# A change to a kernel

A Trainium2 kernel in raw Bass. Each change is traced through the code before it is run; then its result is given, and at the end why.

## The inputs

From the reference program:

~~~python
D_MODEL = 1024
BATCH = 1
SEQ = 256
DEPTH = 2
HEAD_DIM = 64
N_HEADS_A = 8
N_HEADS_B = 8
N_KV_B = 2
GQA_GROUP = N_HEADS_B // N_KV_B
DILATED_BRANCHES = ((128, 1), (512, 4), (2048, 16))
SWA_WINDOW = 128
BLK = 128
ROPE_THETA = 10000.0
D_FF = 3584
N_EXPERTS = 8
TOP_K = 2
RMS_EPS = 1e-5
WIDTH_A = N_HEADS_A * HEAD_DIM
WIDTH_B = N_HEADS_B * HEAD_DIM
KV_WIDTH_B = N_KV_B * HEAD_DIM
MIX_WIDTH = WIDTH_A + WIDTH_B
IN_SIZES = (WIDTH_A, WIDTH_A, WIDTH_A, WIDTH_B, KV_WIDTH_B, KV_WIDTH_B)
IN_WIDTH = sum(IN_SIZES)
IN_SPLITS = tuple(int(c) for c in np.cumsum(IN_SIZES)[:-1])
N_DENSE = (DEPTH + 1) // 2
N_MOE = DEPTH // 2
DEPTH_2 = 1
CTX_LEN = 256
GRID_W = 64
N_HEADS = 8
D_ATTN = N_HEADS * 2 * HEAD_DIM
D_HYENA = D_MODEL
SHORT_CONV = 3
FILTER_EMB = 33
FILTER_ORDER = 64
DECAY_TARGET = 1e-2
FAST_DECAY_PCT = 0.3
SLOW_DECAY_PCT = 1.5
D_FF_2 = 2816
Q_BLOCK = 128
N_MOD = 9
N_PROJ = 3 * D_HYENA + 3 * D_ATTN + 2 * D_MODEL
EPS = 1e-6
_drawn_inputs = setup_inputs
def setup_inputs(seed=0):
    out = dict(first_inputs(seed))
    for name, value in second_inputs(seed + 1).items():
        if name != "x":
            out[name + "_2"] = value
    return out
def setup_inputs(seed=0):
    import zlib
    import numpy as np
    out = dict(_drawn_inputs(seed))
    spreads = {}
    factors = {'mix_norm_a': 3.757,
     'mix_norm_b': 3.913,
     'sinks': 4.783,
     'ffn_norm': 3.191,
     'final_norm': 2.795,
     'b_ada_2': 3.733,
     'norm_g_2': 4.8,
     'hy_conv_b_2': 36.881,
     'filt_b1_2': 4.479,
     'filt_b2_2': 4.377,
     'filt_b3_2': 3.135,
     'filt_freq_2': 8.0,
     'lambda_k1_2': 24.632,
     'subln_g_2': 64.0,
     'lambda_q2_2': 3.835,
     'lambda_k2_2': 6.613}
    for name, (base, spread) in spreads.items():
        noise = np.random.default_rng([zlib.crc32(name.encode()), seed]).standard_normal(out[name].shape)
        drawn = base * np.exp(spread * noise) if base else spread * noise
        out[name] = jnp.asarray(drawn.astype(out[name].dtype))
    for name, factor in factors.items():
        out[name] = (out[name] * factor).astype(out[name].dtype)
    return out
~~~

## The kernel

This version passes the check below. Parts that the changes do not touch are left out, as marked.

~~~python
import math
from contextlib import ExitStack
import numpy as np
import concourse.bass as bass
from concourse import mybir
F32 = mybir.dt.float32
F32R = mybir.dt.float32r
I32 = mybir.dt.int32
U32 = mybir.dt.uint32
ALU = mybir.AluOpType
ACT = mybir.ActivationFunctionType
X = mybir.AxisListType.X
P = 128
SEQ = 256
D = 1024
KC = D // P
TILES = SEQ // P
HD = 64
# ... lines 19 to 23 left out
BW = 512
FB = 256
NB1 = FF // FB
NB2 = FF2 // FB
NADA = 9 * D // BW
SCALE = HD ** -0.5
# ... lines 30 to 36 left out
def shape_constants():
    L = SEQ
# ... lines 39 to 61 left out
    half = HD // 2
# ... lines 63 to 67 left out
    ss = np.stack([-s, s], 2).reshape(L, HD)
# ... lines 69 to 71 left out
    tt = t[:, None]
# ... lines 73 to 109 left out
def build(nc, t, out, AT1, N1, AT2, N2):
    ctx = ExitStack()
    with ctx:
        def sb(name, shape, dt=F32):
            return ctx.enter_context(nc.sbuf_tensor(name, shape, dt))
        def sem(name):
            return ctx.enter_context(nc.semaphore(name))
# ... lines 117 to 126 left out
        xn = sb("xn", [P, TILES, D])
# ... lines 128 to 133 left out
        gateG = sb("gateG", [P, 4, D])
        fnrow = sb("fnrow", [P, D])
# ... lines 136 to 146 left out
        ss = sb("ss", [P, 4])
        std = sb("std", [P, 4])
        rr = sb("rr", [P, 4])
# ... lines 150 to 163 left out
        with nc.sbuf_tensor("xs", [P, 2, KC, SEQ], F32R) as xs:
# ... lines 165 to 170 left out
        hds = sb("hds", [P, 2, 2, FB // P, P], F32R)
# ... lines 172 to 183 left out
        S = [ar(3584, 4, 384), ar(5120, 4, 384)]
# ... lines 185 to 196 left out
        def down_home(p, b):
            return by_rows(xs[:, 0, :, :] if p["name"] == "ff0x" else hTR[:, :, :]), by_rows(ringH[:, b % 2, :, :])
# ... lines 199 to 243 left out
        ps = ctx.enter_context(nc.psum_tensor("ps", [P, 8, 512], F32))
# ... lines 245 to 252 left out
        ident_in, consts_in, vecs_in, ctx_in, rows_in, pos_in = (sem(n) for n in ("ident_in", "consts_in", "vecs_in", "ctx_in", "rows_in", "pos_in"))
        x_in = [sem(f"x_in{tt}") for tt in range(TILES)]
        c2_in, w4_in, filt_in, rope2_in = (sem(n) for n in ("c2_in", "w4_in", "filt_in", "rope2_in"))
        A_full = [[sem(f"A_full{s}{h}") for h in range(2)] for s in range(2)]
        B_full = [sem(f"B_full{s}") for s in range(2)]
        A_lo_free = sem("A_lo_free")
        tile_done = sem("tile_done")
        vt_done, vt_copied, c_silu = sem("vt_done"), sem("vt_copied"), sem("c_silu")
        row_copied, spread, spread_copied, gain_in, pool_step, mods_ready = (sem(n) for n in ("row_copied", "spread", "spread_copied", "gain_in", "pool_step", "mods_ready"))
        act_step, dve_step = sem("act_step"), sem("dve_step")
        ang_ready, table_ready = sem("ang_ready"), sem("table_ready")
        x_ready, x_tile, eps_ready = sem("x_ready"), sem("x_tile"), sem("eps_ready")
        pn_std, pn_xn, pn_tp, pn_hi, pn_lo = (sem(n) for n in ("pn_std", "pn_xn", "pn_tp", "pn_hi", "pn_lo"))
        nrm_std, nrm_xn, nt_tp, nt_act, nt_dve = (sem(n) for n in ("nrm_std", "nrm_xn", "nt_tp", "nt_act", "nt_dve"))
        pj_act, pj_dve = sem("pj_act"), sem("pj_dve")
        silu_done, h_ready, tp_done, hdT_ready, down_done, acc_free = (sem(n) for n in ("silu_done", "h_ready", "tp_done", "hdT_ready", "down_done", "acc_free"))
        A_high, A_split = sem("A_high"), sem("A_split")
        B_high, B_low = sem("B_high"), sem("B_low")
        hd_high = sem("hd_high")
        xs_high, xs_split, xr_high, xr_split, xg_high, xg_split = (sem(n) for n in ("xs_high", "xs_split", "xr_high", "xr_split", "xg_high", "xg_split"))
        gcol_ready = sem("gcol_ready")
        rope_ready, qt_tp, qt_act, qt_dve = (sem(n) for n in ("rope_ready", "qt_tp", "qt_act", "qt_dve"))
        sc_done, nm_ready, e_ready, p_ready = (sem(n) for n in ("sc_done", "nm_ready", "e_ready", "p_ready"))
        pt_done, pt_act, pt_dve, pv_done, o_done = (sem(n) for n in ("pt_done", "pt_act", "pt_dve", "pv_done", "o_done"))
        rt_done, rt_ready, rt_exp = sem("rt_done"), sem("rt_ready"), sem("rt_exp")
        slot_mm, most_ready, col_ready, sel_ready, selg_ready = (sem(n) for n in ("slot_mm", "most_ready", "col_ready", "sel_ready", "selg_ready"))
        gathered, xg_ready, selg_tp, selgT_ready, mixed_back, added = (sem(n) for n in ("gathered", "xg_ready", "selg_tp", "selgT_ready", "mixed_back", "added"))
        f_mm, f_arg, f_sin, f_dec, f_h = (sem(n) for n in ("f_mm", "f_arg", "f_sin", "f_dec", "f_h"))
        k_mm, k_copied, rn_mm = sem("k_mm"), sem("k_copied"), sem("rn_mm")
        z_used, ut_tp, ut_copied, u_mm, y_ready, i_mm, i_used = (sem(n) for n in ("z_used", "ut_tp", "ut_copied", "u_mm", "y_ready", "i_mm", "i_used"))
        lam_ready, sl_sq, sl_std = sem("lam_ready"), sem("sl_sq"), sem("sl_std")
        s2_mm, s2_max, s2_exp, s2_p, s2_tp, s2_pt, s2_pv, s2_o = (sem(n) for n in ("s2_mm", "s2_max", "s2_exp", "s2_p", "s2_tp", "s2_pt", "s2_pv", "s2_o"))
        gates_open = sem("gates_open")
        y_mixed = sem("y_mixed")
# ... lines 287 to 293 stand in the diff
        A_LANDED, TILES_THROUGH, landed, through = [], [], [[0, 0], [0, 0]], 0
        SPLIT = {}
        def take(nb, loads, tiles):
            nonlocal a, through
            for _ in range(nb):
# ... lines 299 to 303 left out
        def proj(name, nb, tiles=2, by="both", split=False):
            nonlocal ja, jd, q
            ph[name] = dict(a=a, nb=nb, ja=ja, jd=jd, td=through, tiles=tiles, by=by, q=q, name=name)
            q += nb if split else 0
            take(nb, 1, tiles)
            ja += {"both": nb * tiles // 2, "act": nb * tiles}.get(by, 0)
            jd += {"both": nb * tiles // 2, "dve": nb * tiles}.get(by, 0)
        def ffn(name, nb, times=1, loads=2):
# ... lines 312 to 376 left out
        def pairs(eng, nb, first=0, straight=False):
# ... lines 378 to 390 left out
        def blocks(eng, nb, body, head=1):
# ... lines 392 to 404 left out
        def ffn_count(p, T, e, i, u, tt, back=0):
            return e * (2 * p["nb"]) + i * 4 + (2 * u + (tt + 1) * (2 // T) - 2 * back + p["s"])
        def thru(p, T, e, i, u, tt, back=0):
# ... lines 408 to 420 left out
            def done(self, ins):
                ins.then_inc(self.sm, 1)
                self.n += 1
                self.eng.wait_ge(self.sm, self.n)
        block = ctx.enter_context(nc.Block())
        @block.sync
        def _(sp):
# ... lines 428 to 448 left out
            def load_ffn(p, wg, wu, wd, e=0, ring=None, also=None):
                nb = p["nb"]
                vd = wd.rearrange("(k p) n -> p k n", p=P)
                def A(n, i, u):
                    a0 = p["a"] + u
                    for h in range(2):
                        if isinstance(i, int) and i == 0 and a0 - 2 not in SPLIT:
                            half_free(a0, h)
                        else:
                            sp.wait_ge(A_split, e * (2 * nb) + i * 4 + (2 * (p["q"] + u) - 3 + h))
                        sl = slice(4 * h, 4 * h + 4)
                        sp.dma_start(ringA[:, a0 % 2, sl, 0:FB], w2d(wg)[:, sl, bass.ds(n * FB, FB)]).then_inc(A_full[a0 % 2][h], 16)
                        sp.dma_start(ringA[:, a0 % 2, sl, FB:BW], w2d(wu)[:, sl, bass.ds(n * FB, FB)]).then_inc(A_full[a0 % 2][h], 16)
                def B(n, i, u):
                    b0 = p["b"] + u
                    v = e * nb + i * 2 + (b0 - 1)
                    if started(v):
                        sp.wait_ge(B_low, v)
# ... lines 467 to 490 left out
            def load_experts(p, wg, wu, wd):
                nb = p["nb"]
                def A(e, i, u):
                    a0 = p["a"] + u
                    for h in range(2):
                        if isinstance(e, int) and isinstance(i, int) and i == 0:
                            half_free(a0, h)
                        else:
                            sp.wait_ge(A_split, e * (2 * nb) + i * 4 + (2 * (p["q"] + u) - 3 + h))
                        sl = slice(4 * h, 4 * h + 4)
                        sp.dma_start(ringA[:, a0 % 2, sl, :], w2d((wg, wu)[u](e))[:, sl, bass.ds(i * BW, BW)]).then_inc(A_full[a0 % 2][h], 16)
                def B(e, i, u):
                    n, b0 = i * 2 + u, p["b"] + u
                    v = e * nb + i * 2 + (b0 - 1)
                    if started(v):
                        sp.wait_ge(B_low, v)
# ... lines 507 to 522 left out
            rows = [("attn_norm", 16), ("ffn_norm", 16), ("mix_norm_a", 8), ("mix_norm_b", 8), ("norm_g_2", 48),
# ... lines 524 to 537 left out
            for l in range(2):
                wi = t["w_in"][l * D:(l + 1) * D, :]
                p = ph[f"in{l}"]
                for n in range(5):
                    if l or n:
                        load_A(p["a"] + n, n, wi, FB if n == 4 else BW)
                    if l == 0 and n == 1:
                        sp.dma_start(fnrow[:, :], t["final_norm"].partition_broadcast(P)).then_inc(rows_in, 16)
# ... lines 546 to 567 left out
            for n, nm in enumerate(("filt_b1_2", "filt_b2_2", "filt_b3_2", "filt_freq_2")):
# ... lines 569 to 571 left out
            sp.dma_start(xn[0:64, :, :].rearrange("p a b -> p (a b)"), t["filt_w4_2"]).then_inc(w4_in, 16)
# ... lines 573 to 576 left out
            for n, nm in enumerate(("lambda_q1_2", "lambda_k1_2", "lambda_q2_2", "lambda_k2_2")):
# ... lines 578 to 581 left out
            load_proj(ph["q2"], t["w_in_2"], 3 * D)
            load_proj(ph["kv2"], t["w_in_2"], 4 * D)
            load_proj(ph["gt2"], t["w_in_2"], 6 * D)
            load_proj(ph["dao"], t["w_da_out_2"])
            load_proj(ph["wo"], t["w_o_2"])
# ... lines 587 to 595 stand in the diff
            tr = nc.tensor.transpose
            def idle_products(n):
                for _ in range(n):
                    mm(ps[:, 0, :], ident, c1[:, 0:BW], start=True, stop=True)
            def norm(c):
                for k in range(KC):
# ... lines 602 to 606 left out
                    for tt in range(TILES):
                        last = tr(ps[:, 2 + k % 2, tt * P:(tt + 1) * P], xn[:, tt, k * P:(k + 1) * P], ident)
# ... lines 609 to 612 left out
            def turn_rows(nm, tt, hf):
                p = PN[nm]
                pe.wait_ge(pn_xn, p["xn"] + (2 * hf + tt if p["mixed"] else tt) + 1)
# ... lines 616 to 620 left out
            def project_split(p, nm, after):
                nb, T = p["nb"], p["tiles"]
# ... lines 623 to 625 left out
                for n in range(nb):
                    a0 = p["a"] + n
                    cols = FB if nb % 2 and n == nb - 1 else BW
                    for tt in range(T):
                        if n >= 2:
                            pe.wait_ge(*emptied(p, n // 2 - 1, n % 2, tt))
                        for h in range(2):
# ... lines 633 to 642 left out
                            if h == 0:
                                after(n, tt)
                        m.then_inc(tile_done, 1)
            def project(p, lhs, bank=lambda u, tt: 4 + 2 * u + tt, last_cols=BW, between=None):
                nb, T = p["nb"], p["tiles"]
# ... lines 648 to 650 left out
                for n, i, u in pairs(pe, nb, straight=not p["ja"]):
                    a0 = p["a"] + u
                    cols = last_cols if nb % 2 and isinstance(n, int) and n == nb - 1 else BW
                    for tt in range(T):
                        if not (isinstance(n, int) and n < 2):
                            pe.wait_ge(*emptied(p, i - 1, u, tt))
                        for k in range(KC):
                            if tt == 0 and k % 4 == 0:
                                pe.wait_ge(A_full[a0 % 2][k // 4], i * 16 + A_LANDED[a0])
                            m = mm(ps[:, bank(u, tt), 0:cols], lhs(tt, k), ringA[:, a0 % 2, k, 0:cols], start=k == 0, stop=k == KC - 1)
                            if tt == T - 1 and k == 3:
                                m.then_inc(A_lo_free, 1)
# ... lines 663 to 669 stand in the diff
                        for h in range(2):
                            if tt == 0:
                                pe.wait_ge(A_split, 2 * p["q"] + h + 1)
                            rows_split(rows, tt, h)
                            for k in range(4 * h, 4 * h + 4):
                                for n, (l, r) in enumerate(((0, 0), (0, 1), (1, 0))):
                                    m = mm(ps[:, tt, :], lhs(l, tt, k), As[:, h, r, k % 4, :], start=k == 0 and n == 0, stop=k == KC - 1 and n == 2)
                            if h == 1:
                                m.then_inc(tile_done, 1)
                            elif tt == 0:
                                for hf in range(2):
                                    turn_rows(rows, 1, hf)
                            else:
                                m.then_inc(A_lo_free, 1)
                def gu(i, u, h):
                    a_ = e * (2 * nb) + i * 4 + (2 * (p["q"] + u) + h + 1)
                    for tt in range(T):
# ... lines 687 to 691 left out
                        if tt == 0:
                            pe.wait_ge(A_split, a_)
                            if isinstance(i, int) and i == 0 and u == 0:
                                pe.wait_ge(xsm, ready + h)
                        for k in range(4 * h, 4 * h + 4):
                            for n, (l, r) in enumerate(((0, 0), (0, 1), (1, 0))):
                                m = mm(ps[:, bank, :], lhs(l, tt, k), As[:, h, r, k % 4, :], start=k == 0 and n == 0, stop=k == KC - 1 and n == 2)
                        if h == 1:
                            m.then_inc(tile_done, 2 // T)
                    if h == 0:
                        m.then_inc(A_lo_free, 1)
                def turn(i, u):
                    for tt in range(T):
                        pe.wait_ge(h_ready, ffn_count(p, T, e, i, u, tt))
                        v = ffn_count(p, T, e, i, u, tt, 1)
                        if started(v):
                            pe.wait_ge(hdT_ready, v)
# ... lines 709 to 714 stand in the diff
                        buf = tt if T == 2 else u
                        if first and tt == 0 and (p["f"] or not isinstance(e, int)):
                            pe.wait_ge(acc_free, e + p["f"])
                        pe.wait_ge(hdT_ready, ffn_count(p, T, e, i, u, tt))
                        if tt == 0:
                            pe.wait_ge(B_low, e * nb + i * 2 + (p["b"] + u + 1))
                        for q in range(2):
                            for n, (l, r) in enumerate(((0, 0), (0, 1), (1, 0))):
                                for half in range(2):
                                    w = Bs[:, q, r, :] if weights is None else weights[r][:, q, :]
                                    m = mm(ps[:, 4 + 2 * tt + half, :], hds[:, buf, l, q, :], w[:, half * 512:(half + 1) * 512],
                                           start=first and q == 0 and n == 0, stop=q == 1 and n == 2, skip_group_check=True)
                        m.then_inc(down_done, 2 // T)
                def body(i, u, last):
                    lead = leads and isinstance(i, int) and i == 0 and u == 0
                    prev = (i, 0) if u else (i - 1, 1)
                    if lead and rows:
# ... lines 732 to 734 left out
                    if turns_free and isinstance(i, int):
                        turns_free(2 * i + u)
                    if not lead:
                        turn(*prev)
                    gu(i, u, 1)
                    if last and drains:
# ... lines 741 to 747 stand in the diff
                        after(2 * i + u)
                blocks(pe, nb, body, head)
            moe = ph["moe"]
            def gate_or_up(e, i, u, h, T, lhs, ready, rows_split_):
                for tt in range(T):
                    bank = u if T == 1 else 2 * u + tt
                    if h == 0:
                        full, half = ffn_count(moe, 2, e, i - 1, 1, 1), ffn_count(moe, 2, e, i, 0, tt, 1)
                        if T == 2 and u == 0 and started(half):
                            pe.wait_ge(hdT_ready, half)
                        if started(full):
                            pe.wait_ge(h_ready if u else silu_done, full)
                    if tt == 0:
                        pe.wait_ge(A_split, e * (2 * NB1) + i * 4 + (2 * (moe["q"] + u) + h + 1))
                        if isinstance(i, int) and i == 0 and u == 0:
                            pe.wait_ge(rows_split_, ready + h)
                    for k in range(4 * h, 4 * h + 4):
                        for n, (l, r) in enumerate(((0, 0), (0, 1), (1, 0))):
                            m = mm(ps[:, bank, :], lhs(l, tt, k), As[:, h, r, k % 4, :], start=k == 0 and n == 0, stop=k == KC - 1 and n == 2)
                    if h == 1:
                        m.then_inc(tile_done, 2 // T)
                if h == 0:
                    m.then_inc(A_lo_free, 1)
            def turn_part(e, i, u, T, bank=2, follows=True):
                for tt in range(T):
                    pe.wait_ge(h_ready, ffn_count(moe, T, e, i, 1, tt))
                    v = ffn_count(moe, T, e, i, u, tt, 1)
                    if follows and started(v):
                        pe.wait_ge(hdT_ready, v)
# ... lines 777 to 780 left out
            def down_part(e, i, u, T, weights=None, qs=range(2)):
                first = isinstance(i, int) and i == 0 and u == 0
                for tt in range(T):
                    if first and tt == 0:
                        pe.wait_ge(acc_free, e + moe["f"])
                    pe.wait_ge(hdT_ready, ffn_count(moe, T, e, i, u, tt))
                    if tt == 0:
                        pe.wait_ge(B_low, e * NB1 + i * 2 + (moe["b"] + u + 1))
# ... lines 789 to 793 left out
                    if 1 in qs:
                        m.then_inc(down_done, 2 // T)
# ... lines 796 to 827 left out
            def expert(e):
                first, final = isinstance(e, int) and e == 0, isinstance(e, int) and e == NE - 1
                def after(n):
# ... lines 831 to 858 left out
            def spread_row(n, bank=1):
# ... lines 860 to 868 left out
                else:
                    for q, (g, who) in enumerate(GATE_OF[m]):
                        pe.wait_ge(spread_copied, units_before(n) + q)
                        mm(ps[:, bank, :], k1("pick")[:, who * P:(who + 1) * P], arow[:, n % 2, :], start=True, stop=True).then_inc(spread, 1)
# ... lines 873 to 886 left out
            def heads(l):
                def head(h):
# ... lines 889 to 892 left out
                def turn_heads(c):
# ... lines 894 to 897 left out
                    for tt in range(TILES):
                        rows = qkv[:, tt, c * P:(c + 1) * P] if c < 8 else qkv[:, tt, 1536 + (c - 8) * P:1536 + (c - 7) * P] if c < 12 else kdup[:, tt, (c - 12) * P:(c - 11) * P]
# ... lines 900 to 975 left out
            split_stream = lambda l, tt, k: xs[:, l, k, tt * P:(tt + 1) * P]
# ... lines 977 to 1168 left out
            def project_late(p, first, lhs):
                for n in range(p["nb"]):
                    G = first + n
                    for h in range(2):
# ... lines 1173 to 1175 left out
                        for tt in range(TILES):
# ... lines 1177 to 1179 left out
                            if h:
                                m.then_inc(tile_done, 1)
# ... lines 1182 to 1209 left out
            def gates_part(n):
# ... lines 1211 to 1217 left out
                if half:
                    m.then_inc(tile_done, 1)
# ... lines 1220 to 1251 left out
            for n in range(2):
                for h in range(2):
                    weights_split(p, n, h)
                    for tt in range(TILES):
# ... lines 1256 to 1258 left out
                        if h:
                            m.then_inc(tile_done, 1)
# ... lines 1261 to 1266 left out
            for n, h, tt in ((0, 0, 0), (0, 0, 1), (0, 1, 0), (1, 0, 0), (1, 1, 0), (0, 1, 1), (1, 0, 1), (1, 1, 1)):
# ... lines 1268 to 1274 left out
                if h:
                    m.then_inc(tile_done, 1)
                elif tt == TILES - 1:
                    m.then_inc(A_lo_free, 1)
                if n == 0 and h == 0 and tt == 0:
                    pe.wait_ge(y_mixed, 4)
# ... lines 1281 to 1287 stand in the diff
            ch = Chain(pool, pool_step)
            pool.wait_ge(vt_copied, 1)
            pool.wait_ge(spread_copied, units_before(16))
            for m, j in COL_OF.items():
                last = G.tensor_tensor(modT[:, j, :, :], modT[:, j, :, :], vcol[:, 2, 8 * m:8 * m + 8].unsqueeze(2).broadcast_to([P, KC, 2]), ALU.add)
# ... lines 1293 to 1301 left out
            for w, (gain, bias, rows_, fac) in enumerate(((1, 2, (0, 1), 0.5), (3, 5, (2,), 1.0), (5, 8, (3,), 0.5))):
                pool.dma_start(vec_row, t["b_ada_2"][bias * D:(bias + 1) * D].partition_broadcast(P)).then_inc(gain_in, 16)
# ... lines 1304 to 1314 left out
        def _(act):
            A = nc.scalar.activation
            ch = Chain(act, act_step)
            def squares(src, nparts, eps, dst=None):
# ... lines 1319 to 1323 left out
                A(std[:, 0:2 * nparts], ss[:, 0:2 * nparts], ACT.Sqrt, bias=epsc[eps], scale=1.0 / n).then_inc(nrm_std, 1)
            epsc = {1e-5: small[:, 500:501], 1e-6: small[:, 501:502]}
            def norm(c, wait, src, scale, bias=None, dst=None, nparts=1, eps=1e-5, parts=False):
# ... lines 1327 to 1336 left out
            def chunks(c, scale, bias, dst, parts=False):
                for k in range(0, KC, 2):
                    act.wait_ge(nt_tp, 8 * c + k + 1)
                    kw = {} if bias is None else dict(bias=bias(k))
                    A(dst[:, k, :], ps[:, 2 + k % 2, 0:SEQ], ACT.Copy if bias is None else ACT.Identity, scale=scale(k), **kw).then_inc(nt_act, 1)
# ... lines 1342 to 1352 left out
            def tile_root(j0, j1, n, eps=1e-5):
                A(std[:, j0:j1], ss[:, j0:j1], ACT.Sqrt, bias=epsc[eps], scale=1.0 / n).then_inc(pn_std, 1)
# ... lines 1355 to 1362 left out
            def late_high(p, n, h):
                a0 = p["a"] + n
                if not (p["name"] == "wo" and n == 1):
                    act.wait_ge(*((tile_done, TILES_THROUGH[a0 - 1]) if h else (A_lo_free, a0)))
# ... lines 1367 to 1372 left out
            def copy_out(p, dst, func=ACT.Copy, last_cols=BW, bank=lambda u, tt: 4 + 2 * u + tt, straight=True):
                nb, T = p["nb"], p["tiles"]
                for n, i, u in pairs(act, nb, straight=straight):
                    cols = last_cols if nb % 2 and isinstance(n, int) and n == nb - 1 else BW
                    for tt in range(0, T, 2 if p["by"] == "both" else 1):
                        act.wait_ge(tile_done, i * (2 * T) + (u * T + tt + 1 + p["td"]))
                        A(dst(tt, n, cols), ps[:, bank(u, tt), 0:cols], func).then_inc(pj_act, 1)
            def A_parts(p, e, i, u, h, fresh=False):
# ... lines 1381 to 1385 left out
                else:
                    act.wait_ge(tile_done, e * (2 * p["nb"]) + i * 4 + TILES_THROUGH[p["a"] + u - 1])
# ... lines 1388 to 1396 left out
            def feed(p, T, e=0, ahead=False, head=1, leads=True, drains=True, before=None, within=None, split_rows=None):
                nb = p["nb"]
                def hidden(i, u):
                    for tt in range(T):
                        act.wait_ge(tp_done, ffn_count(p, T, e, i, u, tt))
                        v = ffn_count(p, T, e, i, u, tt, 1)
                        if started(v):
                            act.wait_ge(down_done, v)
                        A(hds[:, tt if T == 2 else u, 0, :, :].rearrange("p a b -> p (a b)"), ps[:, 2 + tt, 0:FB], ACT.Copy).then_inc(hd_high, 2 // T)
                def body(i, u, last):
                    if before and isinstance(i, int):
                        before(2 * i + u)
                    if not (leads and isinstance(i, int) and i == 0 and u == 0):
                        hidden(*((i, 0) if u else (i - 1, 1)))
                    if within and isinstance(i, int):
                        within(2 * i + u)
                    nxt = (i + 1, 0) if u else (i, 1)
                    if not last or ahead:
                        A_parts(p, e, *nxt, 0)
                    if last and split_rows:
                        split_rows(0)
                    b0 = p["b"] + u
                    if last and drains:
                        act.wait_ge(B_full[b0 % 2], e * (8 * nb) + i * 16 + 16 * (b0 // 2 + 1))
                        A(down_home(p, b0)[0], ringB[:, b0 % 2, :, :], ACT.Copy).then_inc(B_high, 1)
                    for tt in range(T):
                        act.wait_ge(tile_done, thru(p, T, e, i, u, tt))
                        v = ffn_count(p, T, e, i, u, tt, 3 - T)
                        if started(v):
                            act.wait_ge(h_ready, v)
                        A(sg[:, tt if T == 2 else u, :], ps[:, tt if T == 2 else u, 0:FB], ACT.Silu).then_inc(silu_done, 2 // T)
                    if not last or ahead:
                        A_parts(p, e, *nxt, 1)
                    if last and split_rows:
                        split_rows(1)
                    if last and drains:
                        hidden(i, u)
                        return
                    act.wait_ge(B_full[b0 % 2], e * (8 * nb) + i * 16 + 16 * (b0 // 2 + 1))
                    v = ffn_count(p, 2, e, i, u, 1, 1)
                    if started(v):
                        act.wait_ge(down_done, v)
                    A(Bs[:, :, 0, :], ringB[:, b0 % 2, :, :], ACT.Copy).then_inc(B_high, 1)
                blocks(act, nb, body, head)
# ... lines 1441 to 1567 left out
                    act.wait_ge(tile_done, p["td"])
# ... lines 1569 to 1590 left out
                    act.wait_ge(tile_done, p["td"] + 2 * n + 1)
# ... lines 1592 to 1710 left out
            def x_rows(n):
# ... lines 1712 to 1714 left out
                if n in (2, 3):
                    tt = n - 2
                    scale, shift = mod_cols(0, 0)
# ... lines 1718 to 1742 left out
            def context_out(q):
                n, tt = q // 2, q % 2
                act.wait_ge(tile_done, ph["kvc"]["td"] + q + 1)
                A((Vc if n < 2 else Kc)[:, tt, (n % 2) * BW:(n % 2 + 1) * BW], ps[:, tt, :], ACT.Copy).then_inc(pj_act, 1)
# ... lines 1747 to 1749 left out
            def filter_decay(tt):
                if tt:
                    act.wait_ge(f_h, tt)
                A(decay, k2("absdelta"), ACT.Exp, scale=k2("negt")[:, tt:tt + 1]).then_inc(f_dec, 1)
# ... lines 1754 to 1770 left out
            act.wait_ge(B_low, ph["ff0x"]["b"] + NB2)
# ... lines 1772 to 1783 left out
            for n in range(6):
# ... lines 1785 to 1788 left out
                for c in range(4 * n, 4 * n + 4):
                    act.wait_ge(tile_done, ph["z"]["td"] + c + 1)
                    if c >= 18:
                        act.wait_ge(z_used, c - 1)
                    A(z_dst(c), ps[:, (c + 4) % 8, 0:SEQ], ACT.Identity, scale=taps(1, c), bias=vcol[:, 1, 72 + c:73 + c]).then_inc(z_first, 1)
                late_high(*nxt, 1)
            u_rows(1)
            def linear_part(c):
                if c >= 4:
                    act.wait_ge(i_used, c - 3)
                A(i_tmp(c), uT[:, c, :], ACT.Copy, scale=vcol[:, 0, 112 + c:113 + c]).then_inc(i_lin, 1)
# ... lines 1800 to 1806 left out
            for nm, n in LATE[6:14]:
# ... lines 1808 to 1810 left out
                act.wait_ge(tile_done, p["td"] + 2 * n + 1)
# ... lines 1812 to 1818 left out
            def weigh(n):
# ... lines 1820 to 1822 left out
                for m in range(2):
                    last = A(E2[:, n % 2, m, :], ps[:, 4 + 2 * (n % 2) + m, :], ACT.Exp, bias=small[:, 400 + 2 * (n % 2) + m:401 + 2 * (n % 2) + m],
                             scale=SCALE, accum_out=small[:, 404 + 2 * (n % 2) + m:405 + 2 * (n % 2) + m])
# ... lines 1826 to 1832 left out
            for n in range(16):
# ... lines 1834 to 1843 left out
                if n % 2:
                    tile, p = n // 2, ph["gt2"]
                    act.wait_ge(tile_done, p["td"] + tile + 1)
                    b, tt = tile // 2, tile % 2
                    A((SGh if b < 2 else SGd)[:, tt, (b % 2) * BW:(b % 2 + 1) * BW], ps[:, 1 + 2 * tt, :], ACT.Copy).then_inc(pj_act, 1)
            nc.scalar.preload_act_table(ACT.Sqrt)
            ch.done(head_square(15))
            A(small[:, 432:448], small[:, 416:432], ACT.Sqrt, scale=1.0 / P, bias=epsc[1e-6]).then_inc(sl_std, 1)
# ... lines 1852 to 1856 left out
            for hf in range(2):
                out_high(0, hf, scale=small[:, 257:258])
# ... lines 1859 to 1866 left out
            out_high(4, 0)
            late_high(p, 0, 1)
            out_high(4, 1)
            late_high(p, 1, 0)
            late_high(p, 1, 1)
            nc.scalar.preload_act_table(ACT.Sqrt)
            def mixed_first(tt):
                act.wait_ge(tile_done, p["td"] + 2 * tt + 1)
                ch.done(A(fnrow[:, 0:BW], ps[:, 4 + tt, :], ACT.Square, accum_out=ss[:, tt:tt + 1]))
                ch.done(A(std[:, 2 + tt:3 + tt], ss[:, tt:tt + 1], ACT.Identity, scale=1.0 / D, bias=epsc[1e-6]))
            def mixed_root(tt):
                act.wait_ge(tile_done, p["td"] + 2 * tt + 2)
                ch.done(A(fnrow[:, 0:BW], ps[:, 6 + tt, :], ACT.Square, accum_out=ss[:, 2 + tt:3 + tt]))
                A(std[:, tt:tt + 1], ss[:, 2 + tt:3 + tt], ACT.Sqrt, bias=std[:, 2 + tt:3 + tt], scale=1.0 / D).then_inc(wo_std, 1)
            scale, shift = mod_cols(2, 0)
            def split_rows(tt):
                sl = slice(tt * P, (tt + 1) * P)
                act.wait_ge(pn_tp, PN["ff1"]["tp"] + 2 * tt + 2)
                for j in range(4):
                    last = A(hT[:, 4 + j, sl], ps[:, 2 * tt + 1, j * P:(j + 1) * P], ACT.Identity, scale=scale(4 + j), bias=shift(4 + j))
                ch.done(last)
                act.wait_ge(pn_plain, tt + 1)
# ... lines 1889 to 1891 left out
            A_parts(ph["ff1"], 0, 0, 0, 0, fresh=True)
            mixed_root(0)
            mixed_first(1)
            tile_stats("ff1", 0, x, [(x_mixed, 1)])
# ... lines 1896 to 1898 left out
            A_parts(ph["ff1"], 0, 0, 0, 1, fresh=True)
            tile_stats("ff1", 1, x, [(x_mixed, 2)])
            tile_root(1, 2, D, 1e-6)
            split_rows(1)
            nc.scalar.preload_act_table(ACT.Silu)
# ... lines 1904 to 1912 stand in the diff
            ch = Chain(dve, dve_step)
            def wait(*pairs_):
                for sm, v in pairs_:
                    dve.wait_ge(sm, v)
            def norm(c, name, src, scale, dst, bias=None, nparts=1, parts=None):
                scaled(name, src, nparts)
                chunks(c, scale, dst, bias, parts)
            def scaled(name, src, nparts=1):
                n = D // nparts
                dve.wait_ge(nrm_std, SQ[name])
                ch.done(V.reciprocal(rr[:, 0:2 * nparts], std[:, 0:2 * nparts]))
                for tt in range(TILES):
                    for q in range(nparts):
                        j = tt * nparts + q
                        last = V.tensor_scalar(xn[:, tt, q * n:(q + 1) * n], src[:, tt, q * n:(q + 1) * n], rr[:, j:j + 1], None, ALU.mult)
                last.then_inc(nrm_xn, 1)
            def chunks(c, scale, dst, bias=None, parts=None):
                for k in range(1, KC, 2):
                    dve.wait_ge(nt_tp, 8 * c + k + 1)
                    if bias is None:
                        V.tensor_scalar(dst[:, k, :], ps[:, 3, 0:SEQ], scale(k), None, ALU.mult).then_inc(nt_dve, 1)
                    else:
                        V.tensor_scalar(dst[:, k, :], ps[:, 3, 0:SEQ], scale(k), bias(k), ALU.mult, ALU.add).then_inc(nt_dve, 1)
# ... lines 1936 to 1940 left out
            def tile_scale(nm, tt, src, nth, sl=slice(0, D), j=None):
                p = PN[nm]
                j = tt if j is None else j
                dve.wait_ge(pn_std, p["std"] + nth)
                ch.done(V.reciprocal(rr[:, j:j + 1], std[:, j:j + 1]))
                V.tensor_scalar(tokens(nm)[:, tt, sl], src[:, tt, sl], rr[:, j:j + 1], None, ALU.mult).then_inc(pn_xn, 1)
# ... lines 1947 to 1967 left out
            def copy_out(p, dst, last_cols=BW, bank=lambda u, tt: 4 + 2 * u + tt):
                nb, T = p["nb"], p["tiles"]
                for n, i, u in pairs(dve, nb, straight=True):
                    cols = last_cols if nb % 2 and n == nb - 1 else BW
                    for tt in range(1, T, 2):
                        dve.wait_ge(tile_done, n * T + tt + 1 + p["td"])
                        V.tensor_copy(dst(tt, n, cols), ps[:, bank(u, tt), 0:cols]).then_inc(pj_dve, 1)
            def add_out(p, n, tt):
                dve.wait_ge(tile_done, 2 * n + tt + 1 + p["td"])
# ... lines 1977 to 1991 left out
            def feed(p, T, e=0, ahead=False, head=1, leads=True, drains=True, after=None, within=None, split_rows=None, settles=True):
                nb = p["nb"]
                def hidden(i, u):
                    for tt in range(T):
                        buf = tt if T == 2 else u
                        dve.wait_ge(hd_high, ffn_count(p, T, e, i, u, tt))
                        flat = lambda v: v.rearrange("p a b -> p (a b)")
                        V.tensor_tensor(flat(hds[:, buf, 1, :, :]), ps[:, 2 + tt, 0:FB], f32(flat(hds[:, buf, 0, :, :])), ALU.subtract).then_inc(hdT_ready, 2 // T)
                def body(i, u, last):
                    if not (leads and isinstance(i, int) and i == 0 and u == 0):
                        hidden(*((i, 0) if u else (i - 1, 1)))
                    if within and isinstance(i, int):
                        within(2 * i + u)
                    nxt = (i + 1, 0) if u else (i, 1)
                    if not last or ahead:
                        A_parts(p, e, *nxt, 0)
                    if last and split_rows:
                        split_rows(0)
                    if last and drains:
                        dve.wait_ge(B_high, e * nb + i * 2 + (p["b"] + u + 1))
                        hi, lo = down_home(p, p["b"] + u)
                        V.tensor_tensor(lo, ringB[:, (p["b"] + u) % 2, :, :], f32(hi), ALU.subtract).then_inc(B_low, 1)
                    for tt in range(T):
                        buf = tt if T == 2 else u
                        dve.wait_ge(silu_done, ffn_count(p, T, e, i, u, tt))
                        v = ffn_count(p, T, e, i, u, tt, 3 - T)
                        if started(v):
                            dve.wait_ge(tp_done, v)
                        V.tensor_tensor(hh[:, buf, :], sg[:, buf, :], ps[:, buf, FB:BW], ALU.mult).then_inc(h_ready, 2 // T)
                    if not last or ahead:
                        A_parts(p, e, *nxt, 1)
                    if last and split_rows:
                        split_rows(1)
                    if last and drains:
                        hidden(i, u)
                    else:
                        dve.wait_ge(B_high, e * nb + i * 2 + (p["b"] + u + 1))
                        V.tensor_tensor(Bs[:, :, 1, :], ringB[:, (p["b"] + u) % 2, :, :], f32(Bs[:, :, 0, :]), ALU.subtract).then_inc(B_low, 1)
                    if after and isinstance(i, int):
                        after(2 * i + u)
                blocks(dve, nb, body, head)
                if drains and settles:
                    dve.wait_ge(down_done, e * (2 * nb) + (p["s"] + 2 * nb))
            def unit_low(e, i, u, h):
                A_parts(ph["moe"], e, i, u, h)
            def part_low(e, i, u, T, bank=2):
                flat = lambda v: v.rearrange("p a b -> p (a b)")
                for tt in range(T):
                    buf = u if T == 1 else tt
                    dve.wait_ge(hd_high, ffn_count(ph["moe"], T, e, i, u, tt))
# ... lines 2042 to 2057 left out
            def acc(tt):
                return ps[:, 4 + 2 * tt:6 + 2 * tt, :].rearrange("p a b -> p (a b)")
# ... lines 2060 to 2084 left out
            def expert(e):
                first, final = isinstance(e, int) and e == 0, isinstance(e, int) and e == NE - 1
                def after(n):
# ... lines 2088 to 2199 left out
            for l in range(2):
# ... lines 2201 to 2230 left out
                    dve.wait_ge(tile_done, p["td"] + 2 * n + 2)
# ... lines 2232 to 2266 left out
                def weights(g):
# ... lines 2268 to 2439 left out
                        last = V.tensor_scalar(hT[:, 4 + j, tt * P:(tt + 1) * P], ps[:, 3, j * P:(j + 1) * P], m["scale"](4 + j), m["bias"](4 + j), ALU.mult, ALU.add)
# ... lines 2441 to 2551 left out
            for nm, n in LATE[6:14]:
# ... lines 2553 to 2555 left out
                dve.wait_ge(tile_done, p["td"] + 2 * n + 2)
# ... lines 2557 to 2622 left out
            def mix(n, tt):
                p, c = ph["dao"], slice(n * BW, (n + 1) * BW)
                dve.wait_ge(tile_done, p["td"] + 2 * n + tt + 1)
# ... lines 2626 to 2640 left out
            out_low(4, 0)
            mix(1, 0)
            mix(1, 1)
            weight_low(p, 0, 1)
            out_low(4, 1)
# ... lines 2646 to 2660 stand in the diff
                dve.wait_ge(pn_tp, PN["ff1"]["tp"] + 2 * tt + 1)
                for j in range(4):
                    last = V.tensor_scalar(hT[:, j, tt * P:(tt + 1) * P], ps[:, 2 * tt, j * P:(j + 1) * P], cols["scale"](j), cols["bias"](j), ALU.mult, ALU.add)
                last.then_inc(pn_plain, 1)
            def split_rows(tt):
                for hf in range(2):
                    dve.wait_ge(pn_hi, PN["ff1"]["hi"] + 2 * tt + hf + 1)
# ... lines 2668 to 2690 stand in the diff
    "router": (D, NE), "moe_w_gate": (NE, D, FF), "moe_w_up": (NE, D, FF), "moe_w_down": (NE, FF, D), "final_norm": (D,),
    "c_2": (D,), "ctx_2": (SEQ, D), "c_ctx_2": (D,), "w_ada_2": (D, 9 * D), "b_ada_2": (-1,), "norm_g_2": (-1,),
    "w_ff_in_2": (2 * D, 2 * FF2), "w_ff_out_2": (2 * FF2, D), "w_in_2": (D, 8 * D), "hy_conv_w_2": (-1,), "hy_conv_b_2": (-1,),
    "filt_w1_2": (33, 64), "filt_b1_2": (64,), "filt_w2_2": (64, 64), "filt_b2_2": (64,), "filt_w3_2": (64, 64), "filt_b3_2": (64,),
    "filt_w4_2": (64, 2 * D), "filt_freq_2": (64,), "hy_bias_2": (-1,), "lambda_q1_2": (64,), "lambda_k1_2": (64,),
# ... lines 2696 to 2709 left out
~~~

## The check

Each version is built for the chip and then run in the instruction-level simulator with its race detector on. The run must end, and the outputs must be finite and agree with the reference within bounds. A version can fail by a data race, a semaphore race, a deadlock, NaN or inf, wrong values, a read of memory that it has not written, or a refusal by the build. The simulator fills memory that was never written with NaN and refuses most reads of bytes that still belong to an earlier tile.

## Change 1, to the kernel above

~~~diff
--- before.py
+++ after.py
@@ -287,7 +287,7 @@
         y_high = sem("y_high")
         xh_high, xh_low, z_first, i_lin, u_high, u_split = (sem(n) for n in ("xh_high", "xh_low", "z_first", "i_lin", "u_high", "u_split"))
         o_scaled, ot_tp, ot_hi, ot_lo = (sem(n) for n in ("o_scaled", "ot_tp", "ot_hi", "ot_lo"))
-        wo_std, x_mixed, pn_plain, fin_std, x_out = (sem(n) for n in ("wo_std", "x_mixed", "pn_plain", "fin_std", "x_out"))
+        wo_std, x_mixed, pn_plain, fin_std, x_out, gated, acc_half = (sem(n) for n in ("wo_std", "x_mixed", "pn_plain", "fin_std", "x_out", "gated", "acc_half"))
         out_done = sem("out_done")
         a, b, s, f, ja, jd, q, xc = 0, 0, 0, 0, 0, 0, 0, 0
         ph = {}
@@ -587,9 +587,11 @@
             last = TILES_THROUGH[ph["ff1"]["a"] - 1]
             load_ffn(ph["ff1"], t["w_ff_in_2"][D:2 * D, 0:FF2], t["w_ff_in_2"][D:2 * D, FF2:2 * FF2], t["w_ff_out_2"][FF2:2 * FF2, :], ring=(tile_done, last))
             for tt in range(TILES):
-                sp.wait_ge(x_out, tt + 1)
-                sp.dma_start(out[tt * P:(tt + 1) * P, :], x[:, tt, :]).then_inc(out_done, 16)
-            sp.wait_ge(out_done, 32)
+                for half in range(2):
+                    c = slice(half * BW, (half + 1) * BW)
+                    sp.wait_ge(x_out, 2 * tt + half + 1)
+                    sp.dma_start(out[tt * P:(tt + 1) * P, c], x[:, tt, c]).then_inc(out_done, 16)
+            sp.wait_ge(out_done, 64)
         @block.tensor
         def _(pe):
             mm = nc.tensor.matmul
@@ -663,7 +665,7 @@
                         m.then_inc(tile_done, 1)
                     if between and n == 0:
                         between()
-            def feed(p, lhs, T, e=0, ready=None, xsm=None, after=None, head=1, leads=True, drains=True, rows=None, turns_free=None):
+            def feed(p, lhs, T, e=0, ready=None, xsm=None, after=None, head=1, leads=True, drains=True, rows=None, turns_free=None, halves=False):
                 nb = p["nb"]
                 def gu_rows():
                     for tt in range(T):
@@ -709,6 +711,17 @@
                         for q in range(2):
                             m = tr(ps[:, 2 + tt, q * P:(q + 1) * P], hh[:, tt if T == 2 else u, q * P:(q + 1) * P], ident)
                         m.then_inc(tp_done, 2 // T)
+                def down_halves(i, u, weights):
+                    for tt in range(T):
+                        pe.wait_ge(hdT_ready, ffn_count(p, T, e, i, u, tt))
+                        if tt == 0:
+                            pe.wait_ge(B_low, e * nb + i * 2 + (p["b"] + u + 1))
+                        for half in range(2):
+                            for q in range(2):
+                                for n, (l, r) in enumerate(((0, 0), (0, 1), (1, 0))):
+                                    m = mm(ps[:, 4 + 2 * tt + half, :], hds[:, tt, l, q, :], weights[r][:, q, half * 512:(half + 1) * 512],
+                                           start=False, stop=q == 1 and n == 2, skip_group_check=True)
+                            m.then_inc(down_done if half else acc_half, 1)
                 def down(i, u, tts=range(T), weights=None):
                     first = isinstance(i, int) and i == 0 and u == 0
                     for tt in tts:
@@ -741,7 +754,7 @@
                         down(*prev, tts=(0,))
                         turn(i, u)
                         down(*prev, tts=(1,))
-                        down(i, u, weights=down_home(p, p["b"] + u))
+                        (down_halves if halves else down)(i, u, weights=down_home(p, p["b"] + u))
                     elif not lead:
                         down(*prev)
                     if after and isinstance(i, int):
@@ -1281,7 +1294,7 @@
                     turn_out(YH, 4, 1)
             for hf in range(2):
                 turn_rows("ff1", 0, hf)
-            feed(ph["ff1"], split_stream, 2, rows="ff1")
+            feed(ph["ff1"], split_stream, 2, rows="ff1", halves=True)
         @block.gpsimd
         def _(pool):
             G = nc.gpsimd
@@ -1904,9 +1917,12 @@
             feed(ph["ff1"], 2)
             nc.scalar.preload_act_table(ACT.Sqrt)
             for tt in range(TILES):
+                act.wait_ge(acc_half, tt + 1)
+                ch.done(A(fnrow[:, 0:BW], ps[:, 4 + 2 * tt, :], ACT.Square, accum_out=ss[:, tt:tt + 1]))
+                ch.done(A(std[:, 2 + tt:3 + tt], ss[:, tt:tt + 1], ACT.Identity, scale=1.0 / D, bias=epsc[1e-6]))
                 act.wait_ge(down_done, ph["ff1"]["s"] + 2 * NB2 - 1 + tt)
-                ch.done(A(xn[:, tt, :], ps[:, 4 + 2 * tt:6 + 2 * tt, :].rearrange("p a b -> p (a b)"), ACT.Square, accum_out=ss[:, tt:tt + 1]))
-                A(std[:, tt:tt + 1], ss[:, tt:tt + 1], ACT.Sqrt, bias=epsc[1e-6], scale=1.0 / D).then_inc(fin_std, 1)
+                ch.done(A(fnrow[:, 0:BW], ps[:, 5 + 2 * tt, :], ACT.Square, accum_out=ss[:, 2 + tt:3 + tt]))
+                A(std[:, tt:tt + 1], ss[:, 2 + tt:3 + tt], ACT.Sqrt, bias=std[:, 2 + tt:3 + tt], scale=1.0 / D).then_inc(fin_std, 1)
         @block.vector
         def _(dve):
             V = nc.vector
@@ -2646,15 +2662,15 @@
             for h in range(2):
                 weight_low(p, 1, h)
             A_parts(ph["ff1"], 0, 0, 0, 0)
-            def mixed_out(tt):
+            def mixed_gate(tt, n):
+                c = slice(n * BW, (n + 1) * BW)
+                dve.wait_ge(tile_done, p["td"] + 2 * tt + n + 1)
+                V.tensor_tensor(xn[:, tt, c], ps[:, 4 + 2 * n + tt, :], gateG[:, 2, c], ALU.mult).then_inc(gated, 1)
+            def mixed_add(tt):
                 dve.wait_ge(wo_std, tt + 1)
                 ch.done(V.reciprocal(rr[:, 2 + tt:3 + tt], std[:, tt:tt + 1]))
-                for n in range(2):
-                    c = slice(n * BW, (n + 1) * BW)
-                    last = V.scalar_tensor_tensor(xn[:, tt, c], ps[:, 4 + 2 * n + tt, :], rr[:, 2 + tt:3 + tt], gateG[:, 2, c], ALU.mult, ALU.mult)
-                ch.done(last)
-            def mixed_add(tt):
-                V.tensor_tensor(x[:, tt, :], x[:, tt, :], xn[:, tt, :], ALU.add).then_inc(x_mixed, 1)
+                dve.wait_ge(gated, 2 * tt + 2)
+                V.scalar_tensor_tensor(x[:, tt, :], xn[:, tt, :], rr[:, 2 + tt:3 + tt], x[:, tt, :], ALU.mult, ALU.add).then_inc(x_mixed, 1)
                 dve.wait_ge(x_mixed, tt + 1)
             cols = mod_cols(2, 0)
             def plain_rows(tt):
@@ -2668,23 +2684,34 @@
                     part = (slice(None), slice(4 * hf, 4 * hf + 4), slice(tt * P, (tt + 1) * P))
                     V.tensor_tensor(xs[:, 1, 4 * hf:4 * hf + 4, tt * P:(tt + 1) * P], hT[part], f32(xs[:, 0, 4 * hf:4 * hf + 4, tt * P:(tt + 1) * P]), ALU.subtract).then_inc(pn_lo, 1)
             wait((mods_ready, 4))
-            mixed_out(0)
+            for n in range(2):
+                mixed_gate(0, n)
             mixed_add(0)
+            mixed_gate(1, 0)
             tile_scale("ff1", 0, x, 1)
             plain_rows(0)
-            mixed_out(1)
+            mixed_gate(1, 1)
+            mixed_add(1)
             split_rows(0)
-            mixed_add(1)
             A_parts(ph["ff1"], 0, 0, 0, 1)
             tile_scale("ff1", 1, x, 2)
             plain_rows(1)
             split_rows(1)
             feed(ph["ff1"], 2, settles=False)
             for tt in range(TILES):
+                for half in range(2):
+                    c = slice(half * BW, (half + 1) * BW)
+                    if half:
+                        dve.wait_ge(down_done, ph["ff1"]["s"] + 2 * NB2 - 1 + tt)
+                    else:
+                        dve.wait_ge(acc_half, tt + 1)
+                    V.tensor_tensor(xn[:, tt, c], ps[:, 4 + 2 * tt + half, :], gateG[:, 3, c], ALU.mult).then_inc(gated, 1)
                 dve.wait_ge(fin_std, tt + 1)
                 ch.done(V.reciprocal(rr[:, tt:tt + 1], std[:, tt:tt + 1]))
-                ch.done(V.scalar_tensor_tensor(xn[:, tt, :], acc(tt), rr[:, tt:tt + 1], gateG[:, 3, :], ALU.mult, ALU.mult))
-                V.tensor_tensor(x[:, tt, :], x[:, tt, :], xn[:, tt, :], ALU.add).then_inc(x_out, 1)
+                for half in range(2):
+                    c = slice(half * BW, (half + 1) * BW)
+                    dve.wait_ge(gated, 2 * TILES + 2 * tt + half + 1)
+                    V.scalar_tensor_tensor(x[:, tt, c], xn[:, tt, c], rr[:, tt:tt + 1], x[:, tt, c], ALU.mult, ALU.add).then_inc(x_out, 1)
 LAYOUT = {
     "x": (SEQ, D), "positions": (SEQ,), "attn_norm": (-1,), "w_in": (2 * D, QKV), "mix_norm_a": (-1,), "mix_norm_b": (-1,),
     "sinks": (-1,), "w_out": (2 * D, D), "ffn_norm": (-1,), "dense_w_gate": (D, FF), "dense_w_up": (D, FF), "dense_w_down": (FF, D),
~~~

### Trace

1. The hunks, in order.
 - Semaphores `gated` and `acc_half` are added.
 - SP: four half-row stores wait on `x_out` 1..4, and `out_done` is awaited at 64.
 - PE `feed` gains `halves`. `down_halves` finishes bank 4+2tt (`acc_half`), then 5+2tt (`down_done`), and the drain call selects it for `ff1`.
 - ACT tail: two Squares per tile, one per bank, into `fnrow`, with partial sums in `ss` and `std`.
 - DVE: `mixed_out` becomes `mixed_gate` (PSUM × `gateG[:, 2]` into `xn`), and `mixed_add` multiplies by `rr` and adds `x`. The call order moves.
 - DVE tail: gate products per half, then scaled additions per half, with `x_out` incremented four times.

2. Semaphore supply. The printed names come to about 140. Two more leave them below the 256 that the Trainium skill gives per core, though some declarations are left out.

3. Stores. `x_out` is incremented only by the DVE tail, in the order (0,0), (0,1), (1,0), (1,1), giving 1, 2, 3, 4. SP waits `2 * tt + half + 1`, the same values. The column slices are 0:512 and 512:1024, written by the matching additions. Four DMAs of 16 make 64, awaited only as a total. This closes.

4. `down_halves`. T=2, so `hds[:, tt, ...]` is the old `buf`. Does `start=False` drop a first product? NB2 = 2816/256 = 11, so the drain unit is unit 10 and unit 0 opened the banks. Each bank still gets six products in the same q, n order, with stop on the last. `weights[r]` is the pair from `down_home`, unchanged. `2 // T` was 1 and the new increment is 1 per tile, so `down_done` ends at s+22. The tail waits s+21 and s+22, which are tile 0's and tile 1's last products. `acc_half` gets 1 then 2. `B_low` and `hdT_ready` keep their values. The matmul signals at completion and matmuls finish in order, so bank 4 is complete at `acc_half` 1.

5. PE against readers in the tail. While PE writes bank 5, ACT and DVE may read bank 4. While it writes 6 and 7, they read 4 and 5. The banks differ, so PE does not collide with them.

6. ACT statistics. `std[:, 2+tt]` = ss0/D + eps, then `std[:, tt]` = sqrt(ss1/D + `std[:, 2+tt]`): the mean of all 1024 squares plus eps. Each producer is closed by `ch.done` before its reader. `fnrow` is already Square scratch in `mixed_first`. ACT no longer writes `xn` here, so DVE is free to. The earlier DVE read of `std[:, tt]` by `tile_scale` lies before the whole feed. The bias is a [P, 1] operand, as in `mixed_root`.

7. Gate arithmetic. Old: x + (ps·r·g). New: xn = ps·g, then xn·r + x. The difference is rounding only. `scalar_tensor_tensor` reads and writes the same elements of `x`, with no offset overlap. Each `tensor_tensor` has a single PSUM input, which the Trainium skill's PSUM page permits.

8. `gated` counts. `mixed_gate(0,0)`, `(0,1)` give 1, 2 and `mixed_add(0)` waits 2. `(1,0)`, `(1,1)` give 3, 4 and `mixed_add(1)` waits 4. The tail gives 5, 6 (waits 5, 6), then 7, 8 (waits 7, 8). One engine increments, so there is no ambiguity.

9. Tiles and banks for `mixed_gate`. The PE order raises `tile_done` at (n,tt) = (0,0), (1,0), (0,1), (1,1), that is td+1 to td+4. `mixed_gate(tt, n)` waits td+2tt+n+1 and reads 4+2n+tt: td+1 bank 4, td+2 bank 6, td+3 bank 5, td+4 bank 7. These match.

10. Deadlock from the new order? `mixed_gate(1, 0)` needs td+3, which PE reaches before it turns `ff1` rows. `mixed_add(1)` waits `wo_std` 2 at the place where `mixed_out(1)` formerly waited for it. `split_rows(0)` now follows `mixed_add(1)`, and the latter needs nothing from it. No cycle appears. Part of ACT's order (1896 to 1898) is left out, but the old wait stood at the same point.

11. `xn` hazards. `mixed_gate(0, 0)` starts before `wo_std`. The printed `turn_out(YH, 4, 1)` precedes the second half of tile 0's products, so PE reads issued there are finished at td+1. `mixed_gate(1, 0)` writes `xn[:, 1]` while ACT may run `tile_stats("ff1", 0, ...)`. That body is left out; its source is `x`. `tile_scale` for tile 0 touches row 0. No printed access conflicts.

12. ACT against DVE on one bank, out-projection. ACT `mixed_first(0)` runs after `act.wait_ge(tile_done, p["td"] + 2 * tt + 1)` and reads `ps[:, 4 + tt, :]`, bank 4. DVE `mixed_gate(0, 0)` runs after `dve.wait_ge(tile_done, p["td"] + 2 * tt + n + 1)`, also td+1, and reads bank 4. Does anything order the two reads? Formerly `dve.wait_ge(wo_std, tt + 1)` stood before the DVE read, and `wo_std` is raised by ACT after both Squares. That wait now follows the gate product. So the reads of banks 4, 6, 5 and 7 are all unordered between ACT and DVE, on all four quadrants.

13. The same in the tail. ACT: `act.wait_ge(acc_half, tt + 1)` then Square of bank 4+2tt. DVE: `dve.wait_ge(acc_half, tt + 1)` then the product from the same bank. For the second half both wait `down_done` s+21+tt and read 5+2tt. `fin_std`, which used to order them, is now awaited after the products. At tile 0 both engines are woken by one increment and each streams 512 columns, so overlap is nearly certain.

14. Does read against read matter? The Trainium skill's PSUM page says two engines on one bank and quadrant at once raise a collision, ScalarE read with VectorE read included, and that the readers get wrong data. The printed feeds order such pairs (`silu_done`, `hd_high`), and `split_rows` and `plain_rows` take different banks. Whether the race detector reports a pair of pure reads is not shown.

15. Weighing. Counts, values, shapes and waits close. The one fault found is the unordered ACT and DVE reads of one PSUM bank, met first at bank 4 after td+1 and most surely in the tail. If the check treats concurrent reads of a bank as a conflict, this version fails as a PSUM bank conflict; if it looks only at pairs with a write, it passes. The forecast leans to the conflict.

Verdict before the run: it fails with a data race (chance of passing: 46 in 100).

### Result

The version failed with a data race.

~~~text
PsumBankConflict: PSUM bank conflict (core 0): Activation READ(ps) and the earlier DVE READ(ps) both use PSUM bank 6, partitions 0-31, and nothing orders them: the earlier instruction is DVE instruction #1673 and engine Activation is only synchronized with DVE instructions through #1670.
Prior Instruction I-15579 : DVE TensorTensor wait:S[tile_done]>=404 out=[dt.float32@xn_set+512:[[2048, 128], [1, 512]]] in=[dt.float32@ps_set+3072:[[4096, 128], [1, 512]], dt.float32@gateG_set+2560:[[4096, 128], [1, 512]]] op=AluOpType.mult  update:S[gated]++1
Current Instruction I-12348 : ACT Activation wait:S[tile_done]>=404 out=[dt.float32@fnrow_set:[[1024, 128], [1, 512]], dt.float32@ss_set+2:[[4, 128], [1, 1]]] in=[dt.float32@ps_set+3072:[[4096, 128], [1, 512]], 0, 1, 0] func=ActivationFunctionType.Square  update:S[act_step]++1
~~~

## Trying a fix

Steps 12 and 13 found this fault. At `tile_done` 404, td+2, DVE #1673 is `mixed_gate(0, 1)` and the Activation Square is `mixed_root(0)`, both on bank 6 (3072/512). The repair needs one order per bank at all eight pairs, tail included; Square first adds no new wait to ACT on DVE.

~~~diff
--- before.py
+++ after.py
@@ -289,4 +289,5 @@
         o_scaled, ot_tp, ot_hi, ot_lo = (sem(n) for n in ("o_scaled", "ot_tp", "ot_hi", "ot_lo"))
         wo_std, x_mixed, pn_plain, fin_std, x_out, gated, acc_half = (sem(n) for n in ("wo_std", "x_mixed", "pn_plain", "fin_std", "x_out", "gated", "acc_half"))
+        bank_squared = sem("bank_squared")
         out_done = sem("out_done")
         a, b, s, f, ja, jd, q, xc = 0, 0, 0, 0, 0, 0, 0, 0
@@ -1329,4 +1330,5 @@
             A = nc.scalar.activation
             ch = Chain(act, act_step)
+            bank_ch = Chain(act, bank_squared)
             def squares(src, nparts, eps, dst=None):
                 n = D // nparts
@@ -1886,9 +1888,9 @@
             def mixed_first(tt):
                 act.wait_ge(tile_done, p["td"] + 2 * tt + 1)
-                ch.done(A(fnrow[:, 0:BW], ps[:, 4 + tt, :], ACT.Square, accum_out=ss[:, tt:tt + 1]))
+                bank_ch.done(A(fnrow[:, 0:BW], ps[:, 4 + tt, :], ACT.Square, accum_out=ss[:, tt:tt + 1]))
                 ch.done(A(std[:, 2 + tt:3 + tt], ss[:, tt:tt + 1], ACT.Identity, scale=1.0 / D, bias=epsc[1e-6]))
             def mixed_root(tt):
                 act.wait_ge(tile_done, p["td"] + 2 * tt + 2)
-                ch.done(A(fnrow[:, 0:BW], ps[:, 6 + tt, :], ACT.Square, accum_out=ss[:, 2 + tt:3 + tt]))
+                bank_ch.done(A(fnrow[:, 0:BW], ps[:, 6 + tt, :], ACT.Square, accum_out=ss[:, 2 + tt:3 + tt]))
                 A(std[:, tt:tt + 1], ss[:, 2 + tt:3 + tt], ACT.Sqrt, bias=std[:, 2 + tt:3 + tt], scale=1.0 / D).then_inc(wo_std, 1)
             scale, shift = mod_cols(2, 0)
@@ -1919,8 +1921,8 @@
             for tt in range(TILES):
                 act.wait_ge(acc_half, tt + 1)
-                ch.done(A(fnrow[:, 0:BW], ps[:, 4 + 2 * tt, :], ACT.Square, accum_out=ss[:, tt:tt + 1]))
+                bank_ch.done(A(fnrow[:, 0:BW], ps[:, 4 + 2 * tt, :], ACT.Square, accum_out=ss[:, tt:tt + 1]))
                 ch.done(A(std[:, 2 + tt:3 + tt], ss[:, tt:tt + 1], ACT.Identity, scale=1.0 / D, bias=epsc[1e-6]))
                 act.wait_ge(down_done, ph["ff1"]["s"] + 2 * NB2 - 1 + tt)
-                ch.done(A(fnrow[:, 0:BW], ps[:, 5 + 2 * tt, :], ACT.Square, accum_out=ss[:, 2 + tt:3 + tt]))
+                bank_ch.done(A(fnrow[:, 0:BW], ps[:, 5 + 2 * tt, :], ACT.Square, accum_out=ss[:, 2 + tt:3 + tt]))
                 A(std[:, tt:tt + 1], ss[:, 2 + tt:3 + tt], ACT.Sqrt, bias=std[:, 2 + tt:3 + tt], scale=1.0 / D).then_inc(fin_std, 1)
         @block.vector
@@ -2666,4 +2668,5 @@
                 c = slice(n * BW, (n + 1) * BW)
                 dve.wait_ge(tile_done, p["td"] + 2 * tt + n + 1)
+                dve.wait_ge(bank_squared, 2 * tt + n + 1)
                 V.tensor_tensor(xn[:, tt, c], ps[:, 4 + 2 * n + tt, :], gateG[:, 2, c], ALU.mult).then_inc(gated, 1)
             def mixed_add(tt):
@@ -2706,4 +2709,5 @@
                     else:
                         dve.wait_ge(acc_half, tt + 1)
+                    dve.wait_ge(bank_squared, 2 * TILES + 2 * tt + half + 1)
                     V.tensor_tensor(xn[:, tt, c], ps[:, 4 + 2 * tt + half, :], gateG[:, 3, c], ALU.mult).then_inc(gated, 1)
                 dve.wait_ge(fin_std, tt + 1)
~~~

ACT raises `bank_squared` to 1 to 4 in the out-projection and 5 to 8 in the tail, and each DVE product waits for its own bank's Square. The Squares wait for nothing the later products supply, except that order around the left-out call of `mixed_root(1)` is only likely. One more semaphore should fit. Remaining risks are a left-out reader of `xn`, a fixed `act_step` count elsewhere, or a second hidden race. Chance of passing: 87 in 100.

The patched version passed the check.

The pass confirms that ordering each Square before its gate product removes the reported conflict; the patched version was not run on a chip. This cures the fault. It gives up overlap of a Square with its own bank's product, but a tile's gate products still need not wait for that tile's `wo_std` or `fin_std` count. The try says that all eight pairs need an order added; the printed lines do not show that for banks 4 and 7 of the out-projection, whose pairs may have been ordered already. The old DVE waits on `tile_done`, `acc_half` and `down_done` stay, now redundant. The position of `mixed_root(1)` was guessed from left-out lines. No run tested the tail hunks alone.

## Why change 1 failed

The rule comes from the check's message and the Trainium skill's PSUM page: ScalarE and VectorE must not read one bank and quadrant together. Before the change, DVE's waits on `wo_std` and `fin_std` stood ahead of its PSUM reads and kept them behind ACT's Squares. The page reports a collision error and mostly wrong data when such reads overlap, so on a chip the failing version's results would be at risk.

The trace in hindsight. The forecast was right. Step 12 decided it, by the moved `wo_std` wait and the shared `tile_done` values; step 13 found the same pattern in the tail.

Step 15, "met first at bank 4 after td+1": the report is bank 6, after td+2. Step 12's "banks 4, 6, 5 and 7 are all unordered" is unproven for banks 4 and 7. The printed lines hold no call of `mixed_first(0)` or `mixed_root(1)`, and DVE runs `A_parts(ph["ff1"], 0, 0, 0, 0)` before its gates, which likely orders the bank 4 pair through ACT.

Step 13's "nearly certain" overlap is a guess, not run. Steps 10 and 11 rested partly on left-out lines. The result settles step 14's doubt: the checker does report two pure reads.

To carry over. When a change moves a PSUM read ahead of a wait on another engine's semaphore, check whether that wait also kept two engines off one bank and quadrant: a ScalarE read and a VectorE read there still need an order between them, even when the same matmul increment wakes both.
